# A change to a kernel

A Trainium2 kernel in Tile for eight cores. Each change is traced through the code before it is run; then its result is given, and at the end why.

## The inputs

From the reference program:

~~~python
D_MODEL = 1024
BATCH = 1
SEQ = 256
DEPTH = 2
N_MIXERS = 2
N_HEADS = 8
HEAD_DIM = D_MODEL // N_HEADS
ATTN_WIDTH = N_HEADS * HEAD_DIM
BLOCK = 256
TOPK_BLOCKS = 3
QUERY_CHUNK = 32
CONV_WIDTH = 3
D_FF = int(math.ceil((8 * D_MODEL / 3) / 256) * 256)
N_ATTN_LAYERS = (DEPTH + 1) // 2
N_CONV_LAYERS = DEPTH // 2
EPS = 1e-6
kernel_name = "hybrid_moba_shortconv_adaln"
_drawn_inputs = setup_float32
def setup_float32(seed: int = 0) -> dict:
    key = jax.random.key(0)
    ks = jax.random.split(key, 16)
    f32 = jnp.float32
    nrm = lambda k, shape, s: (jax.random.normal(k, shape, f32) * s)
    return {
        "x": nrm(ks[0], (BATCH, SEQ, D_MODEL), 1.0),
        "c": nrm(ks[1], (BATCH, D_MODEL), 1.0),
        "w_ada": nrm(ks[2], (DEPTH, D_MODEL, 6 * D_MODEL), 0.5 * D_MODEL ** -0.5),
        "b_ada": nrm(ks[3], (DEPTH, 6 * D_MODEL), 0.02),
        "norm_mix": 1.0 + nrm(ks[4], (DEPTH, D_MODEL), 0.02),
        "norm_ffn": 1.0 + nrm(ks[5], (DEPTH, D_MODEL), 0.02),
        "w_qkv": nrm(ks[6], (N_ATTN_LAYERS, D_MODEL, 3 * ATTN_WIDTH), D_MODEL ** -0.5),
        "w_o": nrm(ks[7], (N_ATTN_LAYERS, ATTN_WIDTH, D_MODEL), ATTN_WIDTH ** -0.5),
        "q_gain": 1.0 + nrm(ks[8], (N_ATTN_LAYERS, HEAD_DIM), 0.02),
        "k_gain": 1.0 + nrm(ks[9], (N_ATTN_LAYERS, HEAD_DIM), 0.02),
        "w_in": nrm(ks[10], (N_CONV_LAYERS, D_MODEL, 3 * D_MODEL), D_MODEL ** -0.5),
        "conv_w": nrm(ks[11], (N_CONV_LAYERS, CONV_WIDTH, D_MODEL), CONV_WIDTH ** -0.5),
        "w_out": nrm(ks[12], (N_CONV_LAYERS, D_MODEL, D_MODEL), D_MODEL ** -0.5),
        "w_gate_up": nrm(ks[13], (DEPTH, D_MODEL, 2 * D_FF), D_MODEL ** -0.5),
        "w_down": nrm(ks[14], (DEPTH, D_FF, D_MODEL), D_FF ** -0.5),
    }
def setup_float32(seed=0):
    import zlib
    import numpy as np
    out = dict(_drawn_inputs(seed))
    spreads = {}
    factors = {'norm_mix': 4.619, 'norm_ffn': 6.491, 'q_gain': 8.0, 'k_gain': 8.0}
    for name, (base, spread) in spreads.items():
        noise = np.random.default_rng([zlib.crc32(name.encode()), seed]).standard_normal(out[name].shape)
        drawn = base * np.exp(spread * noise) if base else spread * noise
        out[name] = __import__('jax').numpy.asarray(drawn.astype(out[name].dtype))
    for name, factor in factors.items():
        out[name] = (out[name] * factor).astype(out[name].dtype)
    return out
def setup_inputs():
    return {k: jnp.asarray(v).astype(jnp.bfloat16) for k, v in setup_float32(0).items()}
~~~

## The kernel

This version passes the check below. Lines that stand in the diff are not repeated here, as marked.

~~~python
from concourse import bass, mybir
ALL = ("core_a", "core_b", "hbm")
BF = mybir.dt.bfloat16
F32 = mybir.dt.float32
AF = mybir.ActivationFunctionType
OP = mybir.AluOpType
# ... lines 7 to 13 stand in the diff
def input_shard_spec():
    return {
        "c": (None, ALL),
        "w_ada": (None, ALL, None),
        "w_o": (None, None, ALL),
        "w_out": (None, None, ALL),
        "w_down": (None, ALL, None),
        "conv_w": (None, None, ALL),
    }
def kernel(tc, ins, outs):
    nc = tc.nc
    out = outs[0]
    with (
        tc.sbuf_pool(name="w", bufs=1) as wp,
        tc.sbuf_pool(name="a", bufs=1) as ap,
        tc.sbuf_pool(name="t", bufs=3) as tp,
        tc.sbuf_pool(name="g", bufs=6) as gp,
        tc.psum_pool(name="psA", bufs=4) as psA,
        tc.psum_pool(name="psS", bufs=2) as psS,
        tc.psum_pool(name="psT", bufs=1) as psT,
        tc.psum_pool(name="psW", bufs=1) as psW,
        tc.manual_schedule(),
    ):
        V, S, T, G, Y = nc.vector, nc.scalar, nc.tensor, nc.gpsimd, nc.sync
        def bank():
            return psA.tile([128, 512], F32, name="mm")
        def small():
            return psS.tile([128, 512], F32, name="sm")
        cT = ap.tile([128, 1], BF, name="cT")
        wada = [wp.tile([128, 2048], BF, name=f"wada{i}") for i in range(6)]
        xt = [ap.tile([128, 1024], BF, name=f"xt{h}") for h in H]
        Y.dma_start(out=cT[:], in_=ins["c"].rearrange("o p -> p o"))
        S.dma_start(out=wada[0][:], in_=ins["w_ada"][0, :, 0:2048])
        for h in H:
            Y.dma_start(out=xt[h][:], in_=ins["x"][0, h * 128 : (h + 1) * 128, :])
        epst = ap.tile([128, 1], F32, name="epst")
        V.memset(epst[:], EPS)
        onb = ap.tile([128, 512], BF, name="onb")
        V.memset(onb[:], 1.0)
        onf = ap.tile([128, 128], F32, name="onf")
        V.memset(onf[:], 1.0)
        idf = ap.tile([128, 128], F32, name="idf")
        G.memset(idf[:], 0.0)
        G.affine_select(out=idf[:], in_=idf[:], compare_op=OP.not_equal, fill=1.0, base=0,
                        pattern=[[-1, 128]], channel_multiplier=1)
        negm = ap.tile([128, 128], BF, name="negm")
        G.memset(negm[:], 0.0)
        G.affine_select(out=negm[:], in_=negm[:], compare_op=OP.is_ge, fill=-1e30, base=0,
                        pattern=[[-1, 128]], channel_multiplier=1)
        idb = ap.tile([128, 128], BF, name="idb")
        V.tensor_copy(idb[:], idf[:])
        cu = ap.tile([128, 258], BF, name="cu")
        V.memset(cu[:, 0:2], 0.0)
        vpid = V.partition_id()
        tpid = T.partition_id()
        pw = psW.tile([128, 512], F32, name="warm")
        def warm(n):
            for _ in range(n):
                T.matmul(pw[:], lhsT=onb[:, 0:128], rhs=onb[:], start=True, stop=True)
        S.preload_act_table_set(LNEXP)
        prm = ap.tile([128, 128], BF, name="prm")
        prm2 = ap.tile([5, 128], BF, name="prm2")
        Y.dma_start(out=prm[0:96, :], in_=ins["b_ada"].rearrange("l (m f) -> (l m) f", f=128))
        Y.dma_start(out=prm[96:112, :], in_=ins["norm_mix"].rearrange("l (m f) -> (l m) f", f=128))
        Y.dma_start(out=prm[112:128, :], in_=ins["norm_ffn"].rearrange("l (m f) -> (l m) f", f=128))
        e = ap.tile([128, 1], F32, name="e")
        S.activation(e[:], cT[:], AF.Exp, scale=-1.0)
        pid = Y.partition_id()
        wq = [wp.tile([128, 8, 128], BF, name=f"wq{c}") for c in range(3)]
        wo = wp.tile([128, 8, 128], BF, name="wo")
        gu = [[wp.tile([128, 4, 352], BF, name=f"gu{l}_{i}") for i in range(4)] for l in range(2)]
        wd = [[wp.tile([FT[j], 1024], BF, name=f"wd{l}_{j}") for j in range(3)] for l in range(2)]
# ... lines 86 to 115 stand in the diff
        wis = [wiv[:, :, c, bass.ds(pid * 128, 128)] for c in range(3)]
        for kh in range(2):
            for c in (1, 0):
                load_cols(wq[c], wqs[c], (kh,))
        load(prm2[0:1, :], ins["q_gain"][:, :])
        load(prm2[1:2, :], ins["k_gain"][:, :])
        load(prm2[2:5, :], ins["conv_w"][0])
        load_cols(wq[2], wqs[2])
# ... lines 124 to 146 stand in the diff
        z_r = [ap.tile([128, 8, 128], BF, name=f"z_r{h}") for h in H]
        pd_s = [[ap.tile([128, 8, 128], BF, name=f"pd_s{i}_{h}") for h in H] for i in range(2)]
# ... lines 149 to 165 stand in the diff
                S.activation(ln[:, 0:n], src, AF.Ln, bias=epst[:])
                S.activation(dst, ln[:, 0:n], AF.Exp, scale=-0.5)
            V.tensor_scalar(e[:], e[:], 1.0, None, OP.add)
            V.reciprocal(e[:], e[:])
            scf = ap.tile([128, 1], F32, name="scf")
            V.tensor_mul(scf[:], cT[:], e[:])
            sc2 = ap.tile([128, 2], BF, name="sc2")
            V.tensor_copy(sc2[:, 0:1], scf[:])
            V.tensor_tensor(sc2[:, 1:2], scf[:], sc2[:, 0:1], OP.subtract)
            mods = ap.tile([128, 2, 6, 8], F32, name="mods")
            modsv = mods[:].rearrange("p l c k -> p (l c k)")
            prmT = ap.tile([128, 128], F32, name="prmT")
            prm2T = ap.tile([128, 5], F32, name="prm2T")
            def ada_mm(g):
                n = ada_n[g]
                ps = small()
                pv = ps[:, 0 : 2 * n].rearrange("p (m t) -> p m t", t=2)
                for m in range(n):
                    T.matmul(pv[:, m, :], lhsT=wada[ada_w[g][m // 16]][:, (m % 16) * 128 : (m % 16 + 1) * 128],
                             rhs=sc2[:], start=True, stop=True)
                return pv
            def ada_send(g, pv):
# ... lines 188 to 194 stand in the diff
            warm(4)
            ada_send(0, ada_mm(0))
            ms = ap.tile([128, 2], F32, name="ms")
            rt = ap.tile([128, 2], F32, name="rt")
            xTt = [ap.tile([128, 4, 256], BF, name=f"xT{i}") for i in range(2)]
            xT = [xTt[k // 4][:, k % 4, :] for k in range(8)]
            px = [psA.tile([128, 4, 256], BF, name="mm") for _ in range(2)]
            for h in H:
                for k in range(8):
                    T.transpose(px[k // 4][:, k % 4, h * 128 : (h + 1) * 128], xt[h][:, k * 128 : (k + 1) * 128], idb[:])
                junk = tp.tile([128, 1024], BF, name="junk")
                S.activation(junk[:], xt[h][:], AF.Square, scale=1.0 / 32, accum_out=ms[:, h : h + 1])
            V.tensor_copy(xTt[0][:], px[0][:])
            V.tensor_copy(xTt[1][:], px[1][:])
            pt = psT.tile([128, 1024], BF, name="tp")
            T.transpose(pt[:, 0:128], prm[:], idb[:])
            for h in H:
                T.transpose(pt[:, 256 + h * 128 : 384 + h * 128], xt[h][:, bass.ds(tpid * 128, 128)], idb[:])
            V.tensor_copy(prmT[:], pt[:, 0:128])
            warm(5)
            rsq(rt[:], ms[:])
            ada_recv(0)
            s0 = ap.tile([128, 8], F32, name="s0")
            V.scalar_tensor_tensor(s0[:], mods[:, 0, 1, :], 1.0, prmT[:, 96:104], OP.add, OP.mult)
            shb = ap.tile([128, 8, 2], BF, name="shb")
            V.tensor_copy(shb[:, :, 0], mods[:, 0, 0, :])
            V.tensor_tensor(shb[:, :, 1], mods[:, 0, 0, :], shb[:, :, 0], OP.subtract)
            dgs = []
            for h in H:
                dg = tp.tile([128, 128], F32, name="dg")
                V.tensor_scalar(dg[:], idf[:], rt[:, h : h + 1], None, OP.mult)
                dgs.append(dg)
            prb = small()
            for h in H:
                T.matmul(prb[:, h * 128 : (h + 1) * 128], lhsT=onf[:], rhs=dgs[h][:], start=True, stop=True)
            xh = ap.tile([128, 8, 256], BF, name="xh")
            xl = ap.tile([128, 8, 256], BF, name="xl")
            rb = ap.tile([128, 256], F32, name="rb0")
            gqk = ap.tile([128, 1], F32, name="gqk")
            gown = ap.tile([128, 4], F32, name="gown")
            pb = small()
            pbv = pb[:, 0:6].rearrange("p (c t) -> p c t", t=2)
            bq = ap.tile([128, 3], F32, name="bq")
            bqs = ap.tile([128, 2], F32, name="bqs")
            psq, psk = bank(), bank()
            for k in range(8):
                S.activation(xh[:, k, :], xT[k], AF.Copy, scale=s0[:, k : k + 1])
                V.scalar_tensor_tensor(xl[:, k, :], xT[k], s0[:, k : k + 1], xh[:, k, :], OP.mult, OP.subtract)
                if k == 0:
                    V.tensor_copy(rb[:], prb[:, 0:256])
                if k == 4:
                    V.tensor_copy(
                        gown[:], prmT[:, 96:128].rearrange("p (i k) -> p i k", k=8)[:, :, bass.ds(vpid, 1)].rearrange("p i k -> p (i k)"))
                for t, xx in enumerate((xh, xl)):
                    for c, ps in ((1, psk), (0, psq)):
                        T.matmul(ps[:, 0:256], lhsT=wq[c][:, k, :], rhs=xx[:, k, :],
                                 start=(k == 0 and t == 0), stop=(k == 7 and t == 1))
                if k == 5:
                    for c in range(2):
                        for j in range(8):
                            T.matmul(pbv[:, c, :], lhsT=wq[c][:, j, :], rhs=shb[:, j, :], start=(j == 0), stop=(j == 7))
                if k == 7:
                    V.tensor_reduce(bq[:, 0:2], pbv[:, 0:2, :], AX.X, OP.add)
                    V.tensor_scalar(bqs[:], bq[:, 0:2], 128.0 ** -0.5, None, OP.mult)
            T.transpose(pt[:, 128:133], prm2[:], idb[0:5, 0:5])
            psv = bank()
            def value(h):
                for k in range(8):
                    T.matmul(psv[:, h * 128 : (h + 1) * 128], lhsT=xh[:, k, h * 128 : (h + 1) * 128],
                             rhs=wq[2][:, k, :], start=(k == 0), stop=(k == 7))
            value(0)
            tq = ap.tile([128, 256], F32, name="tq")
            tk = ap.tile([128, 256], F32, name="tk")
            sqk = ap.tile([128, 256], BF, name="sqk")
            sqq = ap.tile([128, 256], BF, name="sqq")
            V.tensor_tensor(tk[:], psk[:, 0:256], rb[:], OP.mult)
            S.activation(sqk[:], tk[:], AF.Square, scale=128.0 ** -0.5, bias=bqs[:, 1:2])
            V.tensor_copy(prm2T[:], pt[:, 128:133])
            V.tensor_tensor(tq[:], psq[:, 0:256], rb[:], OP.mult)
            S.activation(sqq[:], tq[:], AF.Square, scale=128.0 ** -0.5, bias=bqs[:, 0:1])
            kn = ap.tile([128, 256], F32, name="kn")
            V.tensor_scalar(gqk[:], prm2T[:, 0:1], prm2T[:, 1:2], 128.0 ** -0.5, OP.mult, OP.mult)
            V.tensor_scalar(kn[:], tk[:], bq[:, 1:2], None, OP.add)
            qf = ap.tile([128, 256], F32, name="qf")
            V.tensor_scalar(qf[:], tq[:], bq[:, 0:1], gqk[:], OP.add, OP.mult)
            for k in range(8):
                T.matmul(pbv[:, 2, :], lhsT=wq[2][:, k, :], rhs=shb[:, k, :], start=(k == 0), stop=(k == 7))
            V.tensor_reduce(bq[:, 2:3], pbv[:, 2:3, :], AX.X, OP.add)
            pk = small()
            T.matmul(pk[:, 0:256], lhsT=onb[:, 0:128], rhs=sqk[:], start=True, stop=True)
            for h in H:
                T.matmul(pk[:, 256 + h : 257 + h], lhsT=sqq[:, h * 128 : (h + 1) * 128], rhs=onb[:, 0:1], start=True, stop=True)
            ss = []
            for h in H:
                n = 128 * (h + 1)
                s = bank()
                if h:
                    T.matmul(s[:, 0:128], lhsT=qf[:, 128:256], rhs=kn[:, 0:128], start=True, stop=True)
                T.matmul(s[:, n - 128 : n], lhsT=idb[:], rhs=negm[:], start=True, stop=False)
                T.matmul(s[:, n - 128 : n], lhsT=qf[:, h * 128 : (h + 1) * 128], rhs=kn[:, n - 128 : n], start=False, stop=True)
                ss.append(s)
            value(1)
            vt = ap.tile([128, 2, 128], BF, name="vt")
            rk = ap.tile([128, 258], F32, name="rk")
            lnk = ap.tile([128, 258], F32, name="lnk")
            S.activation(lnk[:], pk[:, 0:258], AF.Ln, bias=epst[:])
            S.activation(rk[:], lnk[:], AF.Exp, scale=-0.5)
            rq = rk[:, 256:258]
            mx = ap.tile([128, 2], F32, name="mx")
            nb = ap.tile([128, 2], F32, name="nb")
            rs = ap.tile([128, 2], F32, name="rs")
            P = ap.tile([128, 2, 256], BF, name="P")
            ada1 = ada_mm(1)
            sc = ap.tile([128, 2, 256], F32, name="sc")
            for h in H:
                n = 128 * (h + 1)
                V.tensor_tensor_reduce(out=sc[:, h, 0:n], in0=ss[h][:, 0:n], in1=rk[:, 0:n], scale=rq[:, h : h + 1], scalar=-3.0e38,
                                       op0=OP.mult, op1=OP.max, accum_out=mx[:, h : h + 1])
                V.tensor_scalar(nb[:, h : h + 1], mx[:, h : h + 1], -1.0, None, OP.mult)
                S.activation(P[:, h, 0:n], sc[:, h, 0:n], AF.Exp, bias=nb[:, h : h + 1], accum_out=rs[:, h : h + 1])
            for h in H:
                S.activation(vt[:, h, :], psv[:, h * 128 : (h + 1) * 128], AF.Copy, scale=rt[:, h : h + 1])
            xo = [[ap.tile([128, 128], F32, name=f"xo{i}_{h}") for h in H] for i in range(4)]
            for h in H:
                V.tensor_copy(xo[0][h][:], pt[:, 256 + h * 128 : 384 + h * 128])
            ada_send(1, ada1)
            pT = psT.tile([128, 1024], BF, name="tp")
            for h in H:
                n = 128 * (h + 1)
                V.reciprocal(rs[:, h : h + 1], rs[:, h : h + 1])
                V.tensor_scalar(P[:, h, 0:n], P[:, h, 0:n], rs[:, h : h + 1], None, OP.mult)
                PT = tp.tile([128, 2, 128], BF, name="PT")
                for j in range(h + 1):
                    T.transpose(pT[:, (h + j) * 128 : (h + j + 1) * 128], P[:, h, j * 128 : (j + 1) * 128], idb[:])
                V.tensor_copy(PT[:, 0 : h + 1, :], pT[:, h * 128 : h * 128 + n].rearrange("p (i t) -> p i t", t=128))
                po = bank()
# ... lines 331 to 368 stand in the diff
                r = ap.tile([128, 1, 128], F32, name=f"rb{i}_{h}")
                rsq(r[:, 0, :], ps[:, 0:128])
# ... lines 371 to 465 stand in the diff
                        ps = bank()
                        for s in range(4):
                            for j in range(3):
                                d = q * 4 + s
                                T.matmul(ps[:, s * 128 : (s + 1) * 128], lhsT=wd[l][j][:, d * 128 : (d + 1) * 128],
                                         rhs=f[0 : FT[j], j, :], start=(j == 0), stop=(j == 2))
                        pv = ps[:].rearrange("p (s t) -> p s t", s=4)
                        if q == 0:
# ... lines 474 to 542 stand in the diff
                V.tensor_copy(f_s[h][:], pf[h][:, 0:128])
                gather(f_r[h], f_s[h])
                Y.dma_start(out=out[0, h * 128 : (h + 1) * 128, :], in_=f_r[h][:].rearrange("p r f -> p (r f)"))
~~~

## The check

Each version is built for the chip and then run in the instruction-level simulator with its race detector on. The run must end, and the outputs must be finite and agree with the reference within bounds. A version can fail by a data race, a semaphore race, a deadlock, NaN or inf, wrong values, a read of memory that it has not written, or a refusal by the build. The simulator fills memory that was never written with NaN and refuses most reads of bytes that still belong to an earlier tile. Tile gives a tile its slot at its first write; tiles of one tag take their slots in the order in which the code first writes them, while other ready work may be reordered; a deadlock over slots is found when the kernel is built.

## Change 1, to the kernel above

~~~diff
--- before.py
+++ after.py
@@ -7,7 +7,6 @@
 AX = mybir.AxisListType
 EPS = 1e-6
 FT = (128, 128, 96)
-DEPTH = 5
 LNEXP = "natural_log_exp_and_others"
 SILU = "silu_and_others"
 H = range(2)
@@ -86,30 +85,29 @@
         win = [wp.tile([128, 8, 128], BF, name=f"win{c}") for c in range(3)]
         wou = wp.tile([128, 8, 128], BF, name="wou")
         flow = []
-        def load(dst, src, gate=None):
+        def load(dst, src, depth=5, gate=None):
             d = Y.dma_start(out=dst, in_=src)
             sync = mybir.DependencyInfo(mybir.DependencyClass.Sync, mybir.DependencyReason.DATA)
-            if len(flow) >= DEPTH:
-                tc.add_manual_dep(d.ins, flow[-DEPTH].ins.name, sync, reason="paced load")
+            if len(flow) >= depth:
+                tc.add_manual_dep(d.ins, flow[-depth].ins.name, sync, reason="paced load")
             if gate is not None:
                 tc.add_manual_dep(d.ins, gate.ins.name, sync, reason="load behind an exchange")
             flow.append(d)
-        def load_gu(l, gate=None):
+        def load_gu(l, kh, **kw):
             guv = ins["w_gate_up"][l].rearrange("(k p) (c f) -> p k c f", p=128, c=2)
-            for kh in range(2):
-                for c in range(2):
-                    load(gu[l][c * 2 + kh][:], guv[:, kh * 4 : kh * 4 + 4, c, bass.ds(pid * 352, 352)], gate)
-        def load_wd(l, gate=None):
+            for c in range(2):
+                load(gu[l][c * 2 + kh][:], guv[:, kh * 4 : kh * 4 + 4, c, bass.ds(pid * 352, 352)], **kw)
+        def load_wd(l, **kw):
             for j in range(3):
-                load(wd[l][j][:], ins["w_down"][l, j * 128 : j * 128 + FT[j], :], gate)
-        def load_cols(dst, src, halves=(0, 1), gate=None):
+                load(wd[l][j][:], ins["w_down"][l, j * 128 : j * 128 + FT[j], :], **kw)
+        def load_cols(dst, src, halves=(0, 1), **kw):
             for kh in halves:
-                load(dst[:, kh * 4 : kh * 4 + 4, :], src[:, kh * 4 : kh * 4 + 4, :], gate)
-        def load_ada(i):
+                load(dst[:, kh * 4 : kh * 4 + 4, :], src[:, kh * 4 : kh * 4 + 4, :], **kw)
+        def load_ada(i, **kw):
             l, q = divmod(i, 3)
             for p in range(2):
                 load(wada[i][:, p * 1024 : p * 1024 + 1024],
-                     ins["w_ada"][l, :, q * 2048 + p * 1024 : q * 2048 + p * 1024 + 1024])
+                     ins["w_ada"][l, :, q * 2048 + p * 1024 : q * 2048 + p * 1024 + 1024], **kw)
         wqv = ins["w_qkv"][0].rearrange("(k p) (c f) -> p k c f", p=128, c=3)
         wqs = [wqv[:, :, c, bass.ds(pid * 128, 128)] for c in range(3)]
         wiv = ins["w_in"][0].rearrange("(k p) (c f) -> p k c f", p=128, c=3)
@@ -124,23 +122,18 @@
         load_ada(1)
         load_ada(2)
         load_cols(wo, ins["w_o"][0].rearrange("(k p) f -> p k f", p=128))
-        load_gu(0)
-        load_wd(0)
-        load_ada(3)
-        load_ada(4)
-        load_ada(5)
-        def load_conv(gate):
-            for c in (1, 2, 0):
-                load_cols(win[c], wis[c], gate=gate)
-            load_cols(wou, ins["w_out"][0].rearrange("(k p) f -> p k f", p=128), gate=gate)
-        ada_n = (16, 32, 48)
-        ada_w = ((0,), (1, 2), (3, 4, 5))
+        load_gu(0, 0)
+        load_gu(0, 1, depth=4)
+        ada_b = (0, 16, 48, 64)
+        ada_n = (16, 32, 16, 32)
+        ada_w = ((0,), (1, 2), (3,), (4, 5))
         ada_s = [ap.tile([128, n], F32, name=f"adas{i}") for i, n in enumerate(ada_n)]
         ada_r = [ap.tile([128, 8, n], F32, name=f"adar{i}") for i, n in enumerate(ada_n)]
         o_s = [ap.tile([128, 128], BF, name=f"o_s{h}") for h in H]
         o_r = [ap.tile([128, 8, 128], BF, name=f"o_r{h}") for h in H]
         xs_s = [[ap.tile([128, 128], BF, name=f"xs_s{i}_{h}") for h in H] for i in range(3)]
-        xs_r = [[ap.tile([128, 8, 128], BF, name=f"xs_r{i}_{h}") for h in H] for i in range(3)]
+        xs_e = [[ap.tile([128, 8, 130], BF, name=f"xs_r{i}_{h}") for h in H] for i in range(3)]
+        xs_r = [[t[:, :, 0:128] for t in p] for p in xs_e]
         sq_s = [[ap.tile([1, 128], F32, name=f"sq_s{i}_{h}") for h in H] for i in range(3)]
         sq_r = [[ap.tile([8, 128], F32, name=f"sq_r{i}_{h}") for h in H] for i in range(3)]
         z_s = [ap.tile([128, 128], BF, name=f"z_s{h}") for h in H]
@@ -149,17 +142,19 @@
         pd_r = [[ap.tile([128, 8, 128], BF, name=f"pd_r{i}_{h}") for h in H] for i in range(2)]
         f_s = [ap.tile([128, 128], BF, name=f"f_s{h}") for h in H]
         f_r = [ap.tile([128, 8, 128], BF, name=f"f_r{h}") for h in H]
-        shared = [*ada_r, *o_r, *sum(xs_r, []), *sum(sq_r, []), *z_r, *sum(pd_r, []), *f_r]
+        shared = [*ada_r, *o_r, *sum(xs_e, []), *sum(sq_r, []), *z_r, *sum(pd_r, []), *f_r]
         with tc.collective(
             replica_groups=[list(range(8))], shared_outs=[t[:] for t in shared], sems=len(shared)
         ) as cc:
             sems = {id(t): s for t, s in zip(shared, cc.sems)}
-            def bcast(dst, src, **kw):
-                s = sems[id(dst)]
-                inc = cc.remote_dma_broadcast_einops(dst[:], src[:], remote_sem=s, **kw)
-                cc.wait_inc(s, inc, acquire=[dst[:]])
-            def gather(dst, src):
-                bcast(dst, src, repeat="R p f -> S p R f")
+            def bcast(tile, src, **kw):
+                dst = tile[:, :, 0:128] if tile.shape[-1] == 130 else tile[:]
+                sem = sems[id(tile)]
+                inc = cc.remote_dma_broadcast_einops(dst, src[:], remote_sem=sem, **kw)
+                cc.wait_inc(sem, inc, acquire=[dst])
+                return cc.last_trigger
+            def gather(tile, src):
+                return bcast(tile, src, repeat="R p f -> S p R f")
             def rsq(dst, src):
                 n = src.shape[-1]
                 ln = tp.tile([128, 256], F32, name="ln")
@@ -188,7 +183,7 @@
                 V.tensor_reduce(ada_s[g][:], pv, AX.X, OP.add)
                 gather(ada_r[g], ada_s[g])
             def ada_recv(g):
-                b = (0, 16, 48)[g]
+                b = ada_b[g]
                 sl = modsv[:, b : b + ada_n[g]]
                 V.tensor_reduce(sl, ada_r[g][:].rearrange("p r m -> p m r"), AX.X, OP.add)
                 V.tensor_add(sl, sl, prmT[:, b : b + ada_n[g]])
@@ -331,38 +326,33 @@
                 for j in range(h + 1):
                     T.matmul(po[:, 0:128], lhsT=vt[:, j, :], rhs=PT[:, j, :], start=(j == 0), stop=(j == h))
                 S.activation(o_s[h][:], po[:, 0:128], AF.Identity, bias=bq[:, 2:3])
-                gather(o_r[h], o_s[h])
+                o_sent = gather(o_r[h], o_s[h])
+            load_wd(0, depth=3, gate=o_sent)
             own = ap.tile([128, 12], F32, name="own")
             so = ap.tile([128, 3], F32, name="so")
             gs = ap.tile([128, 3], F32, name="gs")
-            shx = [ap.tile([128, 8], BF, name=f"shx{i}") for i in range(3)]
             xsc = [[ap.tile([128, 128], F32, name=f"xsc{i}_{h}") for h in H] for i in range(3)]
-            def own_mods(l):
-                V.tensor_copy(own[:, l * 6 : l * 6 + 6], mods[:, l, :, bass.ds(vpid, 1)].rearrange("p c k -> p (c k)"))
+            def own_mods(l, lo, hi):
+                V.tensor_copy(own[:, l * 6 + lo : l * 6 + hi], mods[:, l, lo:hi, bass.ds(vpid, 1)].rearrange("p c k -> p (c k)"))
             def norm_prep(i, l, csh, gcol, gate):
                 V.scalar_tensor_tensor(so[:, i : i + 1], own[:, l * 6 + csh + 1 : l * 6 + csh + 2], 1.0,
                                        gown[:, gcol : gcol + 1], OP.add, OP.mult)
                 V.tensor_tensor(gs[:, i : i + 1], so[:, i : i + 1], own[:, gate : gate + 1], OP.mult)
-                V.tensor_copy(shx[i][:], mods[:, l, csh, :])
+                V.tensor_copy(xs_e[i][0][:, :, 128], mods[:, l, csh, :])
             def prescale(i, h):
                 V.tensor_scalar(xsc[i][h][:], xo[i][h][:], so[:, i : i + 1], None, OP.mult)
-            ada_recv(1)
-            own_mods(0)
-            norm_prep(0, 0, 3, 2, 2)
-            for h in H:
-                prescale(0, h)
             def update(i, h, ps, gate):
-                d = V.scalar_tensor_tensor(xs_s[i][h][:], ps, gs[:, i : i + 1], xsc[i][h][:], OP.mult, OP.add)
-                gather(xs_r[i][h], xs_s[i][h])
+                V.scalar_tensor_tensor(xs_s[i][h][:], ps, gs[:, i : i + 1], xsc[i][h][:], OP.mult, OP.add)
+                sent = gather(xs_e[i][h], xs_s[i][h])
                 V.scalar_tensor_tensor(xo[i + 1][h][:], ps, own[:, gate : gate + 1], xo[i][h][:], OP.mult, OP.add)
-                return d
+                return sent
             def rows(i, h):
                 sq = tp.tile([128, 128], BF, name="sq")
                 S.activation(sq[:], xo[i + 1][h][:], AF.Square, scale=1.0 / 32)
                 p1 = small()
                 T.matmul(p1[0:1, 0:128], lhsT=onb[:, 0:1], rhs=sq[:], start=True, stop=True)
                 S.copy(sq_s[i][h][:], p1[0:1, 0:128])
-                bcast(sq_r[i][h], sq_s[i][h], repeat="R p f -> S (R p) f")
+                return bcast(sq_r[i][h], sq_s[i][h], repeat="R p f -> S (R p) f")
             def norm_recv(i, h):
                 ps = small()
                 T.matmul(ps[:, 0:128], lhsT=onf[0:8, :], rhs=sq_r[i][h][:], start=True, stop=True)
@@ -371,95 +361,78 @@
                 return r
             def two(r, m=128):
                 return r[0:m].to_broadcast([m, 2, 128])
-            def biases(i, blocks):
-                n = len(blocks)
-                ps = small()
-                b = ap.tile([128, n], F32, name=f"bias{i}")
-                for j, w in enumerate(blocks):
-                    m = w[0].shape[-1]
-                    for k in range(8):
-                        T.matmul(ps[0:m, j : j + 1], lhsT=w[k], rhs=shx[i][:, k : k + 1], start=(k == 0), stop=(k == 7))
-                if n == 3:
-                    V.tensor_copy(b[:], ps[:, 0:3])
-                else:
-                    pv = ps[:, 0:6].rearrange("p (c j) -> p c j", c=2)
-                    bv = b[:].rearrange("p (c j) -> p c j", c=2)
-                    V.tensor_copy(bv[:, :, 0:2], pv[:, :, 0:2])
-                    V.tensor_copy(bv[0:96, :, 2], pv[0:96, :, 2])
-                return b
             def colpar(xr, w):
                 ps = bank()
                 for k in range(8):
                     T.matmul(ps[:, 0:128], lhsT=w[:, k, :], rhs=xr[:, k, :], start=(k == 0), stop=(k == 7))
                 return ps[:, 0:128]
-            def gu_blocks(l):
-                return [
-                    [gu[l][c * 2 + k // 4][:, k % 4, j * 128 : j * 128 + FT[j]] for k in range(8)]
-                    for c in range(2) for j in range(3)
-                ]
-            def ffn(i, l, src, w, gate_col, early, fill1, fill2):
-                blocks = gu_blocks(l)
-                update(i, 0, colpar(src[0], w), gate_col)
-                if early:
-                    rows(i, 0)
-                b = biases(i, blocks)
-                last = update(i, 1, colpar(src[1], w), gate_col)
-                if not early:
-                    rows(i, 0)
-                warm(3)
+            def pair(ps, n, m=128):
+                return ps[0:m, 0 : 2 * n].rearrange("p (c t) -> p c t", c=2)
+            def ffn(i, l, hook):
+                def blk(c, j, k):
+                    return gu[l][c * 2 + k // 4][:, k % 4, j * 128 : j * 128 + FT[j]]
+                b = ap.tile([128, 3, 2], F32, name=f"bias{i}")
                 fs = [ap.tile([128, 3, 128], BF, name=f"f{l}_{h}") for h in H]
-                tg = {}
-                def gate_up(h, j):
+                tg, sg = {}, {}
+                def scaled(h, j, ps, r):
+                    m, n = FT[j], 129 - h
+                    pv = pair(ps, n, m)
+                    if h == 0:
+                        V.tensor_copy(b[0:m, j, :], pv[:, :, 128])
+                    t = gp.tile([128, 2, 128], F32, name="tg")
+                    V.tensor_tensor(t[0:m], pv[:, :, 0:128], two(r, m), OP.mult)
+                    tg[h, j] = t
+                def gate(h, j):
                     m = FT[j]
+                    sg[h, j] = gp.tile([128, 128], F32, name="sg")
+                    S.activation(sg[h, j][0:m], tg[h, j][0:m, 0, :], AF.Silu, bias=b[0:m, j, 0:1])
+                def prod(h, j):
+                    m = FT[j]
+                    V.scalar_tensor_tensor(fs[h][0:m, j, :], tg[h, j][0:m, 1, :], b[0:m, j, 1:2], sg[h, j][0:m], OP.add, OP.mult)
+                def full(h, j):
                     ps = bank()
                     for c in range(2):
                         for k in range(8):
-                            T.matmul(ps[0:m, c * 128 : (c + 1) * 128], lhsT=blocks[c * 3 + j][k], rhs=xs_r[i][h][:, k, :],
+                            T.matmul(ps[0 : FT[j], c * 128 : (c + 1) * 128], lhsT=blk(c, j, k), rhs=xs_r[i][h][:, k, :],
                                      start=(k == 0), stop=(k == 7))
                     return ps
-                def scaled(h, j, ps, r):
-                    m = FT[j]
-                    t = gp.tile([128, 2, 128], F32, name="tg")
-                    V.tensor_tensor(t[0:m], ps[0:m, 0:256].rearrange("p (c t) -> p c t", c=2), two(r, m), OP.mult)
-                    tg[h, j] = t
-                def gate(h, j):
-                    m = FT[j]
-                    t = tg[h, j]
-                    sg = gp.tile([128, 128], F32, name="sg")
-                    S.activation(sg[0:m], t[0:m, 0, :], AF.Silu, bias=b[0:m, j : j + 1])
-                    return sg
-                def prod(h, j, sg):
-                    m = FT[j]
-                    V.scalar_tensor_tensor(fs[h][0:m, j, :], tg[h, j][0:m, 1, :], b[0:m, 3 + j : 4 + j], sg[0:m], OP.add, OP.mult)
-                p0 = gate_up(0, 0)
-                rows(i, 1)
+                pa = [bank() for _ in range(3)]
+                def half(kh, j):
+                    for c in range(2):
+                        for k in range(kh * 4, kh * 4 + 4):
+                            T.matmul(pa[j][0 : FT[j], c * 129 : (c + 1) * 129], lhsT=blk(c, j, k), rhs=xs_e[i][0][:, k, 0:129],
+                                     start=(k == 0 and c == 0), stop=(k == 7), skip_group_check=True)
+                half(0, 0)
+                sent = rows(i, 1)
+                half(0, 1)
+                half(0, 2)
                 rA = norm_recv(i, 0)
-                p1 = gate_up(0, 1)
-                scaled(0, 0, p0, rA)
-                scaled(0, 1, p1, rA)
-                p2 = gate_up(0, 2)
+                half(1, 0)
+                scaled(0, 0, pa[0], rA)
+                half(1, 1)
+                scaled(0, 1, pa[1], rA)
                 rB = norm_recv(i, 1)
                 S.preload_act_table_set(SILU)
-                scaled(0, 2, p2, rA)
-                g00, g01, g02 = gate(0, 0), gate(0, 1), gate(0, 2)
-                fill1(last)
-                p0 = gate_up(1, 0)
-                scaled(1, 0, p0, rB)
-                prod(0, 0, g00)
-                prod(0, 1, g01)
-                g10 = gate(1, 0)
-                p1 = gate_up(1, 1)
-                prod(0, 2, g02)
-                scaled(1, 1, p1, rB)
-                g11 = gate(1, 1)
-                prod(1, 0, g10)
-                fill2()
-                p2 = gate_up(1, 2)
-                scaled(1, 2, p2, rB)
-                g12 = gate(1, 2)
-                prod(1, 1, g11)
-                prod(1, 2, g12)
-                S.preload_act_table_set(LNEXP)
+                half(1, 2)
+                scaled(0, 2, pa[2], rA)
+                for j in range(3):
+                    gate(0, j)
+                p = full(1, 0)
+                scaled(1, 0, p, rB)
+                gate(1, 0)
+                prod(0, 0)
+                prod(0, 1)
+                hook(0, sent)
+                p = full(1, 1)
+                scaled(1, 1, p, rB)
+                gate(1, 1)
+                prod(0, 2)
+                prod(1, 0)
+                p = full(1, 2)
+                scaled(1, 2, p, rB)
+                gate(1, 2)
+                prod(1, 1)
+                prod(1, 2)
                 for h in H:
                     f = fs[h]
                     for q in range(2):
@@ -474,69 +447,108 @@
                             S.copy(pd_s[l][h][:, 0:4, :], pv)
                         else:
                             V.tensor_copy(pd_s[l][h][:, 4:8, :], pv)
-                    bcast(pd_r[l][h], pd_s[l][h], rearrange="R p S f -> S p R f")
+                    sent = bcast(pd_r[l][h], pd_s[l][h], rearrange="R p S f -> S p R f")
+                    hook(1 + h, sent)
             dj = [ap.tile([128, 128], BF, name=f"dj{j}") for j in range(3)]
-            def prep1(gate):
-                load_conv(gate)
-                load_gu(1, gate)
-                ada_send(2, ada_mm(2))
-            def prep2():
-                ada_recv(2)
-                own_mods(1)
-                norm_prep(1, 1, 0, 1, 5)
-                norm_prep(2, 1, 3, 3, 8)
-                for h in H:
-                    prescale(1, h)
-                for j in range(3):
-                    V.tensor_scalar(dj[j][:], idf[:], prm2T[:, 2 + j : 3 + j], None, OP.mult)
-            ffn(0, 0, o_r, wo, 2, False, prep1, prep2)
-            warm(5)
+            ada_recv(1)
+            own_mods(0, 0, 6)
+            norm_prep(0, 0, 3, 2, 2)
+            for h in H:
+                prescale(0, h)
+            warm(2)
+            update(0, 0, colpar(o_r[0], wo), 2)
+            sent = update(0, 1, colpar(o_r[1], wo), 2)
+            rows(0, 0)
+            load_ada(3, depth=2, gate=sent)
+            for c in (1, 2, 0):
+                load_cols(win[c], wis[c], depth=3)
+            load_ada(4, depth=3)
+            warm(1)
+            def hook0(step, sent):
+                if step == 0:
+                    ada_send(2, ada_mm(2))
+                    for j in range(3):
+                        V.tensor_scalar(dj[j][:], idf[:], prm2T[:, 2 + j : 3 + j], None, OP.mult)
+                elif step == 1:
+                    ada_recv(2)
+                    own_mods(1, 0, 2)
+                    norm_prep(1, 1, 0, 1, 5)
+                else:
+                    S.preload_act_table_set(LNEXP)
+                    load_ada(5, depth=3, gate=sent)
+                    load_cols(wou, ins["w_out"][0].rearrange("(k p) f -> p k f", p=128), depth=3)
+                    for h in H:
+                        prescale(1, h)
+            ffn(0, 0, hook0)
+            warm(3)
             for h in H:
                 ps = bank()
                 for r in range(8):
                     T.matmul(ps[:, 0:128], lhsT=idb[:], rhs=pd_r[0][h][:, r, :], start=(r == 0), stop=(r == 7))
-                last = update(1, h, ps[:, 0:128], 5)
-            load_wd(1, last)
+                sent = update(1, h, ps[:, 0:128], 5)
+            load_gu(1, 0, depth=3, gate=sent)
             rows(1, 0)
             rows(1, 1)
-            warm(3)
-            cblk = [[win[c][:, k, :] for k in range(8)] for c in range(3)]
-            bb = biases(1, cblk)
-            for h in H:
-                prescale(2, h)
-            for h in H:
+            warm(1)
+            bb = ap.tile([128, 3], F32, name="bb")
+            pc, pcb, rbs = [], [], []
+            def conv_in(h, cols, n):
+                ps = bank()
+                for i, c in enumerate(cols):
+                    for k in range(8):
+                        T.matmul(ps[:, i * n : (i + 1) * n], lhsT=win[c][:, k, :], rhs=xs_e[1][h][:, k, 0:n],
+                                 start=(k == 0), stop=(k == 7))
+                return ps
+            tcu = [tp.tile([128, 2, 128], F32, name="tcu") for _ in H]
+            t_u = [tp.tile([128, 128], F32, name="t_u") for _ in H]
+            t_b = [tp.tile([128, 128], F32, name="t_b") for _ in H]
+            def conv_mul(h):
+                n, o0 = 129 - h, h * 128
+                if h == 0:
+                    V.tensor_copy(bb[:, 1:3], pair(pc[h], n)[:, :, 128])
+                V.tensor_tensor(tcu[h][:], pair(pc[h], n)[:, :, 0:128], two(rbs[h]), OP.mult)
+                S.activation(t_u[h][:], tcu[h][:, 1, :], AF.Identity, bias=bb[:, 2:3])
+                if h == 0:
+                    V.tensor_copy(bb[:, 0:1], pcb[h][:, 128:129])
+                V.tensor_tensor(t_b[h][:], pcb[h][:, 0:128], rbs[h][:, 0, :], OP.mult)
+                V.scalar_tensor_tensor(cu[:, 2 + o0 : 130 + o0], tcu[h][:, 0, :], bb[:, 1:2], t_u[h][:], OP.add, OP.mult)
+            def conv_out(h):
                 o0 = h * 128
-                pc = bank()
-                for i, c in enumerate((1, 2)):
-                    for k in range(8):
-                        T.matmul(pc[:, i * 128 : (i + 1) * 128], lhsT=cblk[c][k], rhs=xs_r[1][h][:, k, :], start=(k == 0), stop=(k == 7))
-                if h == 0:
-                    rbs = [norm_recv(1, j) for j in H]
-                rb1 = rbs[h]
-                pcb = bank()
-                for k in range(8):
-                    T.matmul(pcb[:, 0:128], lhsT=cblk[0][k], rhs=xs_r[1][h][:, k, :], start=(k == 0), stop=(k == 7))
-                tcu = tp.tile([128, 2, 128], F32, name="tcu")
-                V.tensor_tensor(tcu[:], pc[:, 0:256].rearrange("p (c t) -> p c t", c=2), two(rb1), OP.mult)
-                t_u = tp.tile([128, 128], F32, name="t_u")
-                S.activation(t_u[:], tcu[:, 1, :], AF.Identity, bias=bb[:, 2:3])
-                t_b = tp.tile([128, 128], F32, name="t_b")
-                V.tensor_tensor(t_b[:], pcb[:, 0:128], rb1[:, 0, :], OP.mult)
-                V.scalar_tensor_tensor(cu[:, 2 + o0 : 130 + o0], tcu[:, 0, :], bb[:, 1:2], t_u[:], OP.add, OP.mult)
                 py = small()
                 for j in range(3):
                     T.matmul(py[:, 0:128], lhsT=dj[j][:], rhs=cu[:, j + o0 : j + 128 + o0], start=(j == 0), stop=(j == 2))
-                V.scalar_tensor_tensor(z_s[h][:], t_b[:], bb[:, 0:1], py[:, 0:128], OP.add, OP.mult)
-                gather(z_r[h], z_s[h])
+                V.scalar_tensor_tensor(z_s[h][:], t_b[h][:], bb[:, 0:1], py[:, 0:128], OP.add, OP.mult)
+                return gather(z_r[h], z_s[h])
+            pc.append(conv_in(0, (1, 2), 129))
+            rbs.append(norm_recv(1, 0))
+            pcb.append(conv_in(0, (0,), 129))
+            pc.append(conv_in(1, (1, 2), 128))
+            rbs.append(norm_recv(1, 1))
+            conv_mul(0)
+            conv_out(0)
+            pcb.append(conv_in(1, (0,), 128))
+            conv_mul(1)
+            sent = conv_out(1)
+            load_gu(1, 1, depth=3, gate=sent)
+            ada_send(3, ada_mm(3))
             dgg = ap.tile([128, 128], BF, name="dgg")
-            def prep3(gate):
-                V.tensor_scalar(dgg[:], idf[:], own[:, 11:12], None, OP.mult)
-            ffn(2, 1, z_r, wou, 8, True, prep3, lambda: None)
+            ada_recv(3)
+            own_mods(1, 2, 6)
+            norm_prep(2, 1, 3, 3, 8)
+            for h in H:
+                prescale(2, h)
+            V.tensor_scalar(dgg[:], idf[:], own[:, 11:12], None, OP.mult)
+            update(2, 0, colpar(z_r[0], wou), 8)
+            rows(2, 0)
+            sent = update(2, 1, colpar(z_r[1], wou), 8)
+            load_wd(1, depth=3, gate=sent)
+            warm(1)
+            ffn(2, 1, lambda step, sent: None)
             pf = []
             for h in H:
                 pf.append(bank())
                 T.matmul(pf[h][:, 0:128], lhsT=xo[3][h][:], rhs=idf[:], start=True, stop=False)
-            warm(4)
+            warm(2)
             for h in H:
                 for r in range(8):
                     T.matmul(pf[h][:, 0:128], lhsT=pd_r[1][h][:, r, :], rhs=dgg[:], start=False, stop=(r == 7))
~~~

### Trace

1. Hunks in diff order.
 - Constants: `DEPTH` removed.
 - Loaders: `load` takes `depth=5, gate=None`; `load_gu(l, kh, **kw)` does one half; the other loaders pass `**kw`. All on the Y queue.
 - Load order: `load_gu(0, 0)`, `load_gu(0, 1, depth=4)`; later loads move into the body. The `ada` groups become four; `xs_e` is [128, 8, 130] and `xs_r` is a view of columns 0:128.
 - Exchange: `shared` lists `xs_e`; `bcast` writes and acquires a slice and returns `cc.last_trigger`.
 - `ada_recv`: base from `ada_b`.
 - Attention tail: `load_wd(0, ...)` gated on `o_sent`; `shx` goes, its value goes to column 128 of `xs_e[i][0]`; `own_mods` takes a range.
 - FFN: `biases` goes; `half`, `full`, `pair` and hooks come; tags `mm`, `tg`, `sg`.
 - Conv and tail: split into `conv_in`, `conv_mul`, `conv_out`; a fourth ada exchange; shorter warms.

2. Loader arguments. Old positional gates such as `load(..., gate)` would now land in `depth`. Every remaining call passes `depth=` or `gate=` by name, and `load_cols(wq[c], wqs[c], (kh,))` still puts the halves third. `flow[-depth]` is an older load in every case, so no load names itself or a later one.

3. Is each weight loaded before its reader is written? `wada[3]` is issued after `rows(0, 0)` and read by `ada_mm(2)` in hook step 0. `wada[4]` follows `win`. `wada[5]` and `wou` are in hook step 2, before `ada_mm(3)` and `colpar(z_r[0], wou)`. `gu[1]` half 0 follows `update(1, 1)` and half 1 follows `conv_out(1)`; `wd[1]` follows `update(2, 1)`; all come before `ffn(2, 1, ...)`. `wd[0]` precedes `ffn(0, 0, hook0)`. All fourteen `gu`/`wd` tiles are covered.

4. Can a gate close a cycle? The first gate is the `o_r[1]` trigger. Attention reads `wq`, `wada[0..2]` and parameters, all loaded ungated ahead of it. The second is the `xs` trigger of `update(0, 1)`, needing `wo`, ungated. The third, the last `pd` trigger in `ffn(0)`, needs `gu[0]`, `wd[0]`, `wada[3]` and, for the earlier `ada_recv(2)`, nothing more; all were queued earlier on Y. The gate of `load_gu(1, 0)` is `update(1, 1)`, that of `load_gu(1, 1)` is `conv_out(1)`, needing `win`, earlier. That of `load_wd(1)` needs `wou`, `wada[4]` and `wada[5]`, earlier. No load waits on work that needs itself or a later load.

5. Ada indices. Flat `mods` index is l*48 + c*8 + k. Group 2 has base 48, n = 16: layer 1, c = 0, 1, from `wada[3]` columns 0:2048. Group 3 has base 64, n = 32: c = 2..5, from `wada[4]`, `wada[5]`; m = 31 picks `ada_w[3][1]`, block 15. Ranges end at 96, within `prmT`'s b_ada columns. `own_mods(1, 0, 2)` fills own 6, 7; `norm_prep(1, 1, 0, 1, 5)` reads own 7 and 5. `own_mods(1, 2, 6)` fills 8..11; `norm_prep(2, 1, 3, 3, 8)` reads 10 and 8; `dgg` reads 11. Each is written before its read on V.

6. Semaphores. `shared` has 4 + 2 + 6 + 6 + 2 + 4 + 2 = 26 entries and `sems=len(shared)`. The lookup is `sems[id(tile)]`, and callers pass `xs_e[i][h]`, the very objects listed, rather than the `xs_r` views. Each tile receives one exchange, so no wait sees two exchanges' increments. No other tile has last extent 130: `ada_r` ends in 16 or 32, the others in 128.

7. Column 128. Writer: `V.tensor_copy(xs_e[i][0][:, :, 128], mods[:, l, csh, :])`, eight elements at step 130. Remote writes cover `tile[:, :, 0:128]`, bytes 260r to 260r + 255; the local write covers 260r + 256 and 257. Do they overlap at r = 0, 3, 7? No: 256 against 255, 1036 against 1035, 2076 against 2075. Another core's early arrival therefore touches no byte of the local write.

8. Is column 128 written before any read? i = 0: `norm_prep(0, ...)` precedes `update(0, 0, ...)`. i = 1: hook step 1 precedes `conv_in(0, (1, 2), 129)`. i = 2: before `ffn(2, ...)`. Tile 1 of each pair never gets column 128; its readers are `full` through `xs_r` (128 columns) and `conv_in(1, ..., 128)`. Column 129 is never read. The V-to-T edge is Tile's, and columns 0:128 come through `acquire=[dst]`.

9. PSUM group in `half`. On `pa[0]`: c = 0 k = 0 has start; c = 0 k = 1..3 add to columns 0:129; c = 1 k = 0 has no start at columns 129:258. Does it add to stale data? The Trainium skill's PSUM page says first_mm clears bits over the whole 2 KiB bank on the quadrants written, and a matmul without it overwrites where the bit is clear. Both c use the same FT[j] partitions (128, 128, 96), hence the same quadrants, and columns 129:258 are cleared and overwritten. `half(1, j)` runs k = 4..7 with no start, so nothing clears the partial sums. Between the halves, `rows` and `norm_recv` use the `sm` tag, different banks. 258 fp32 is 1032 bytes, inside one bank.

10. `full` and `conv_in` set start once per column block. The second start clears bits after the first block has finished its eight matmuls; data stay, as the same page says. `pair(ps, 129)` views 258 columns, and `[:, :, 128]` is columns 128 and 257, the bias products for each c. `pair(ps, 128)` views 256 for h = 1, matching `full` and `conv_in(1, ...)`.

11. Bias values. The old path multiplied the same weights by bf16 `shx`; now by bf16 column 128. `b[0:m, j, 0:1]` goes to Silu (c = 0), `b[0:m, j, 1:2]` to the product (c = 1). `scaled(0, j)` writes `b` before `gate(0, j)` and `prod(1, j)`. In the conv, (1, 2) order gives `bb[:, 1]` and `bb[:, 2]`, and `bb[:, 0]` comes from `pcb[0]`; these match `tcu[:, 0]`, `tcu[:, 1]` and `t_b`. Neither bias is scaled by the norm, as before.

12. Slots. `mm` has four: `pa[0..2]` take three, `full(1, 0)` the fourth, `full(1, 1)` takes one freed by `scaled(0, 0)`, which is written earlier. Conv: pc0, pcb0, pc1 are three and pcb1 the fourth. `sm` has two: each norm, `py` and ada tile is read by S or V before a third is needed. `tg` and `sg` take six per FFN against `bufs=6`; the second FFN reuses them after all first-FFN products. `tcu`, `t_u`, `t_b` need two of three.

13. Conv order. `conv_out(0)` reads `cu` 0:130, written by the memset and `conv_mul(0)`; `conv_mul(1)` writes 130:258; `conv_out(1)` reads 128:258, after both. `dj` is written in hook step 0.

14. Activation sets. SILU is preloaded after both `norm_recv` calls, LNEXP in hook step 2 before the conv norms; the second FFN uses no Ln or Exp afterwards. Operands: `z_s` has one PSUM input, `scaled` one; none is given to GpSimd.

15. Prescale order: `prescale(1, h)` in step 2 follows `so[:, 1]` in step 1; `prescale(2, h)` follows `xo[2]` from `update(1, h)`. Each `rows(i, h)` occurs once: (0,0), (2,0) and both of i = 1 outside, (0,1) and (2,1) in `ffn`.

16. Weighing. No fault was reached. The Trainium skill does not say what `cc.last_trigger` returns or how a sliced shared output is accepted; that remains uncertain, as builder behaviour. The riskiest new access is the 129-column read of `xs_e[i][0][:, k, 0:129]`; it closes by the local write in `norm_prep` and the acquired slice `tile[:, :, 0:128]`, on disjoint bytes. The forecast is a pass.

Verdict before the run: it passes the check (chance of passing: 80 in 100).

### Result

The version passed the check.

## Why change 1 passed

A near version failed with a data race:

~~~text
concourse.bass_interp.WorkerRaceCondition: Worker process crashed during simulation: 1 (exit code 1), 2 (exit code 1), 3 (exit code 1), 4 (exit code 1), 5 (exit code 1), 6 (exit code 1), 8 (exit code 1)
Worker 1 raised bass_rust.RaceCondition: Multi-core race on xs_r0_0_227: prior op issued by core 0, current op issued by core 7 (detected on core 0)
WRITE(xs_r0_0_227) without proper synchronization with prior op WRITE(xs_r0_0_227) which is core 0 DVE instruction #61, but this WRITE is only synchronized with core 0 DVE instructions through #52.
The two writes touch different bytes of one aligned 4-byte SBUF block, which the hardware read-modify-writes as a unit.
[cut]
~~~

From that version to this one (the hunks that bear on the fault; 4 others are left out):

~~~diff
--- before.py
+++ after.py
@@ -133,5 +133,5 @@
         o_r = [ap.tile([128, 8, 128], BF, name=f"o_r{h}") for h in H]
         xs_s = [[ap.tile([128, 128], BF, name=f"xs_s{i}_{h}") for h in H] for i in range(3)]
-        xs_e = [[ap.tile([128, 8, 129 - h], BF, name=f"xs_r{i}_{h}") for h in H] for i in range(3)]
+        xs_e = [[ap.tile([128, 8, 130], BF, name=f"xs_r{i}_{h}") for h in H] for i in range(3)]
         xs_r = [[t[:, :, 0:128] for t in p] for p in xs_e]
         sq_s = [[ap.tile([1, 128], F32, name=f"sq_s{i}_{h}") for h in H] for i in range(3)]
~~~

The weakest place is column 128 of `xs_e[i][0]`. The local copy `V.tensor_copy(xs_e[i][0][:, :, 128], mods[:, l, csh, :])` shares a tile with pushes from all eight cores into `tile[:, :, 0:128]`. No printed line orders a peer's push against that copy: `cc.wait_inc(..., acquire=[dst])` holds only this core's later accesses.

The deciding rule comes from the message: a local engine's write and a peer's push into one aligned 4-byte SBUF block, if unordered, race, even on different bytes.

`[128, 8, 130]` keeps the writes apart. With bf16 the row pitch is 260 bytes, a multiple of 4. Pushed data fill bytes 260r to 260r + 255; the copy writes 260r + 256 and 257; the rest of that block is column 129, which nobody writes.

The near version's `129 - h` gave tile `xs_r0_0` a pitch of 258. For r = 0 the copy writes 256 and 257 while row 1 starts at 258, in block 256 to 259. For r = 1 the copy writes 514 and 515, and row 1's own data end at 513, in block 512 to 515. Every one of the eight rows thus meets pushed bytes: an even r meets the start of the next row, and an odd r, 7 included, meets its own data. The message names `xs_r0_0_227`, two WRITEs and DVE instruction #61; that #61 is this copy is likely.

On a chip. No chip run of this version is shown, and a pass in the simulator leaves that open.

The trace in hindsight. The forecast was right. Step 7 came closest: it found the pushed bytes and the copied bytes disjoint, with correct numbers for r = 0, 3 and 7, but that test also holds at pitch 258, where the run failed. The aligned 4-byte block was not checked, nor the start of the next row.

Step 2 is false: "Every remaining call passes `depth=` or `gate=` by name". `load_gu(0, 0)` and `load_ada(1)` pass neither and take `depth=5`.

The result settles for this check step 16's doubts about `cc.last_trigger` and the sliced shared output.

To carry over. When a local column is packed beside remotely written columns of one SBUF tile with no order between the writers, check that the row pitch and the column's start keep the two in separate aligned 4-byte blocks, not merely on different bytes.
